# A change to a kernel

A Trainium2 kernel in Tile for eight cores. Each change is traced through the code before it is run; then its result is given, and at the end why.

## The inputs

From the reference program:

~~~python
D_MODEL = 1024
BATCH = 1
SEQ = 512
DEPTH = 1
N_MEM = 256
XATTN_HEADS = 4
XATTN_HEAD_DIM = D_MODEL // XATTN_HEADS
D_FF = 2816
GLA_HEADS = 4
GLA_DK = 64
GLA_DV = 128
GLA_KEY_W = GLA_HEADS * GLA_DK
GLA_VAL_W = GLA_HEADS * GLA_DV
GATE_RANK = 16
GATE_TAU = 16.0
CHUNK = 64
CONV_W = 512
CONV_K = 3
D_MIX = GLA_VAL_W + CONV_W
EPS = 1e-6
IN_SPLITS = (GLA_KEY_W, GLA_KEY_W, GLA_VAL_W, GLA_VAL_W, GATE_RANK, GATE_RANK,
             CONV_W, CONV_W, CONV_W)
D_IN = sum(IN_SPLITS)
kernel_name = "hybrid_gla_shortconv_macaron_memxattn"
_drawn_inputs = setup_float32
def setup_float32(seed: int = 0) -> dict:
    key = jax.random.key(0)
    ks = iter(jax.random.split(key, 40))
    def dense(shape, fan_in):
        return jax.random.normal(next(ks), shape, jnp.float32) * (fan_in ** -0.5)
    def gain(shape):
        return 1.0 + 0.02 * jax.random.normal(next(ks), shape, jnp.float32)
    def small(shape, scale=0.02, offset=0.0):
        return offset + scale * jax.random.normal(next(ks), shape, jnp.float32)
    L = DEPTH
    return {
        "x": jax.random.normal(next(ks), (BATCH, SEQ, D_MODEL), jnp.float32),
        "mem": jax.random.normal(next(ks), (BATCH, N_MEM, D_MODEL), jnp.float32),
        "ffn1_norm": gain((L, D_MODEL)),
        "ffn1_w_gate": dense((L, D_MODEL, D_FF), D_MODEL),
        "ffn1_w_up": dense((L, D_MODEL, D_FF), D_MODEL),
        "ffn1_w_down": dense((L, D_FF, D_MODEL), D_FF),
        "mix_norm": gain((L, D_MODEL)),
        "w_in": dense((L, D_MODEL, D_IN), D_MODEL),
        "gate_fwd_w": dense((L, GATE_RANK, GLA_KEY_W), GATE_RANK),
        "gate_fwd_b": small((L, GLA_KEY_W), 0.5, 1.0),
        "gate_bwd_w": dense((L, GATE_RANK, GLA_KEY_W), GATE_RANK),
        "gate_bwd_b": small((L, GLA_KEY_W), 0.5, 1.0),
        "gla_norm": gain((L, GLA_VAL_W)),
        "conv_w": dense((L, CONV_K, CONV_W), CONV_K),
        "conv_b": small((L, CONV_W)),
        "w_out": dense((L, D_MIX, D_MODEL), D_MIX),
        "xattn_norm": gain((L, D_MODEL)),
        "mem_norm": gain((L, D_MODEL)),
        "xattn_w_q": dense((L, D_MODEL, D_MODEL), D_MODEL),
        "xattn_w_kv": dense((L, D_MODEL, 2 * D_MODEL), D_MODEL),
        "xattn_w_o": dense((L, D_MODEL, D_MODEL), D_MODEL),
        "ffn2_norm": gain((L, D_MODEL)),
        "ffn2_w_gate": dense((L, D_MODEL, D_FF), D_MODEL),
        "ffn2_w_up": dense((L, D_MODEL, D_FF), D_MODEL),
        "ffn2_w_down": dense((L, D_FF, D_MODEL), D_FF),
        "final_norm": gain((D_MODEL,)),
    }
def setup_float32(seed=0):
    import zlib
    import numpy as np
    out = dict(_drawn_inputs(seed))
    spreads = {}
    factors = {'ffn1_norm': 4.826,
     'gate_bwd_w': 2.696,
     'gla_norm': 8.0,
     'conv_b': 5.562,
     'xattn_norm': 8.0,
     'mem_norm': 8.0,
     'ffn2_norm': 8.0,
     'final_norm': 2.805}
    for name, (base, spread) in spreads.items():
        noise = np.random.default_rng([zlib.crc32(name.encode()), seed]).standard_normal(out[name].shape)
        drawn = base * np.exp(spread * noise) if base else spread * noise
        out[name] = __import__('jax').numpy.asarray(drawn.astype(out[name].dtype))
    for name, factor in factors.items():
        out[name] = (out[name] * factor).astype(out[name].dtype)
    return out
def setup_inputs():
    return {k: jnp.asarray(v).astype(jnp.bfloat16) for k, v in setup_float32(0).items()}
~~~

## The kernel

This version passes the check below.

~~~python
import concourse.bass as bass
import concourse.masks as masks
from concourse import mybir
BF = mybir.dt.bfloat16
F32 = mybir.dt.float32
HF = mybir.dt.float16
AF = mybir.ActivationFunctionType
OP = mybir.AluOpType
GROUP = [list(range(8))]
EPS = 1e-6
XS = 1.0 / 16
NB, BT = 2, 256
FT = [(0, 128), (128, 128), (256, 96)]
def input_shard_spec():
    a = ("core_a", "core_b", "hbm")
    h = ("core_a", "core_b")
    return {
        "ffn1_w_gate": (None, None, a), "ffn1_w_up": (None, None, a), "ffn1_w_down": (None, None, a),
        "ffn2_w_gate": (None, None, a), "ffn2_w_up": (None, None, a), "ffn2_w_down": (None, None, a),
        "mix_norm": (None, a), "xattn_norm": (None, a), "ffn2_norm": (None, a), "final_norm": (a,),
        "gate_fwd_w": (None, None, h), "gate_bwd_w": (None, None, h),
        "gate_fwd_b": (None, h), "gate_bwd_b": (None, h),
        "gla_norm": (None, a), "conv_w": (None, None, a), "conv_b": (None, a),
        "w_out": (None, None, a), "xattn_w_q": (None, None, h), "xattn_w_o": (None, None, a),
    }
def kernel(tc, ins, outs):
    nc = tc.nc
    ET = mybir.EngineType
    with (
        tc.sbuf_pool(name="w", bufs=1) as wp,
        tc.sbuf_pool(name="t", bufs=2) as tp,
        tc.psum_pool(name="pa", bufs=6) as pa,
        tc.psum_pool(name="pb", bufs=2) as pb,
    ):
        with tc.manual_schedule(engines={ET.PE, ET.DVE, ET.Activation, ET.Pool, ET.SP}):
            _body(tc, nc, ins, outs, wp, tp, pa, pb)
def _body(tc, nc, ins, outs, wp, tp, pa, pb):
    V, S, P, G, Q = nc.vector, nc.scalar, nc.tensor, nc.gpsimd, nc.sync
    mm = P.matmul
    def W(shape, dt, name, tag=None, bufs=None):
        return wp.tile(shape, dt, name=name, tag=tag or name, bufs=bufs)
    def PA(name="pa"):
        return pa.tile([128, 512], F32, name=name, tag="pa")
    def PB(name="pb"):
        return pb.tile([128, 512], F32, name=name, tag="pb")
    def PBh(name="pbh"):
        return pb.tile([128, 1024], HF, name=name, tag="pb")
    def PAb(name="pab"):
        return pa.tile([128, 1024], BF, name=name, tag="pa")
    def PBb(name="pbb"):
        return pb.tile([128, 1024], BF, name=name, tag="pb")
    warm = W([128, 256], BF, "warm")
    V.memset(warm[:], 0.0)
    identb = W([128, 128], BF, "identb")
    masks.make_identity(nc, identb[:])
    rows = W([32, 128], BF, "rows")
    G.memset(rows[:], 0.0)
    rows8 = W([8, 128], BF, "rows8")
    S.dma_start(out=rows8[:], in_=ins["ffn1_norm"][0].rearrange("(k p) -> k p", p=128))
    S.preload_act_table_set("natural_log_exp_and_others")
    xn = [W([128, 2, 2, 512], BF, f"xn{b}") for b in range(NB)]
    xsrc = ins["x"][0].rearrange("(t p) d -> p t d", p=128)
    wgu = [[W([128, 8, 352], BF, f"w{c}0", f"w{c}") for c in "gu"]]
    wdn = [W([128, 24, 128], BF, "wdn0", "wdn")]
    def ld_gu(i, k):
        for c in range(2):
            ld_g(i, c, k)
    def ld_g(i, c, k):
        src = ins[f"ffn{i + 1}_w_{'up' if c else 'gate'}"][0].rearrange("(k p) n -> p k n", p=128)
        Q.dma_start(out=wgu[i][c][:, k:k + 4, :], in_=src[:, k:k + 4, :])
    def ld_dn(i):
        src = ins[f"ffn{i + 1}_w_down"][0].rearrange("(r q) n -> q r n", q=352)
        s01 = src[0:256].rearrange("(p f) r n -> p r f n", f=2)
        Q.dma_start(out=wdn[i][:, 0:16, :].rearrange("p (r f) n -> p r f n", f=2), in_=s01)
        Q.dma_start(out=wdn[i][0:96, 16:24, :], in_=src[256:352, :, :])
    for h in range(2):
        Q.dma_start(out=xn[0][:, h, :, :], in_=xsrc[:, 0:2, h * 512:(h + 1) * 512])
    ld_g(0, 0, 0)
    for h in range(2):
        Q.dma_start(out=xn[1][:, h, :, :], in_=xsrc[:, 2:4, h * 512:(h + 1) * 512])
    ld_g(0, 1, 0)
    ld_gu(0, 4)
    memn = W([128, 2, 2, 512], BF, "memn")
    ld_dn(0)
    for h in range(2):
        Q.dma_start(out=memn[:, h, :, :], in_=ins["mem"][0, :, h * 512:(h + 1) * 512].rearrange("(t p) d -> p t d", p=128))
    pid = Q.partition_id()
    hd = pid // 2
    wg2 = W([32, 2, 128], BF, "wg2")
    G.memset(wg2[:], 0.0)
    wi = W([128, 8, 544], BF, "wi")
    win = ins["w_in"][0].rearrange("(k p) n -> p k n", p=128)
    def ld(dst, off, n):
        Q.dma_start(out=wi[:, :, dst:dst + n], in_=win[:, :, bass.ds(off, n)])
    ld(384, 1536, 32)
    ld(256, 256 + hd * 64, 64)
    ld(320, 1568 + pid * 64, 64)
    ld(416, 512 + pid * 64, 64)
    Q.dma_start(out=rows[8:16, :], in_=ins["mem_norm"][0].rearrange("(k p) -> k p", p=128))
    Q.dma_start(out=rows[20:21, 0:64], in_=ins["gate_fwd_b"][:, :])
    Q.dma_start(out=rows[20:21, 64:128], in_=ins["gate_bwd_b"][:, :])
    Q.dma_start(out=rows[22:25, 64:128], in_=ins["conv_w"][0])
    ld(480, 576 + hd * 256 - pid * 64, 64)
    Q.dma_start(out=wg2[0:16, 0, 0:64], in_=ins["gate_fwd_w"][0])
    Q.dma_start(out=wg2[16:32, 1, 64:128], in_=ins["gate_bwd_w"][0])
    def pool_vectors():
        for i, nm in ((16, "mix_norm"), (17, "xattn_norm"), (18, "ffn2_norm")):
            G.dma_start(out=rows[i:i + 1, :], in_=ins[nm][:, :])
        G.dma_start(out=rows[19:20, :], in_=ins["final_norm"].rearrange("(a b) -> a b", a=1))
        G.dma_start(out=rows[21:22, 0:64], in_=ins["gla_norm"][:, :])
        G.dma_start(out=rows[21:22, 64:128], in_=ins["conv_b"][:, :])
    def mix_loads():
        V.memset(wi[0:1, 0, 128:129], 0.0)
        ld(128, hd * 64, 64)
        ld(192, 2592 + pid * 64, 64)
        ld(0, 1024 + pid * 64, 64)
        ld(64, 2080 + pid * 64, 64)
    wkv = W([128, 8, 512], BF, "wkv")
    wout = W([128, 8, 128], BF, "wout")
    wq = W([128, 8, 256], BF, "wq")
    wo = W([128, 8, 128], BF, "wo")
    def late_loads():
        V.memset(wkv[0:1, 0, 0:1], 0.0)
        kvs = ins["xattn_w_kv"][0].rearrange("(k p) n -> p k n", p=128)
        Q.dma_start(out=wkv[:, :, 0:256], in_=kvs[:, :, bass.ds(hd * 256, 256)])
        Q.dma_start(out=wkv[:, :, 256:512], in_=kvs[:, :, bass.ds(1024 + hd * 256, 256)])
    def later_loads():
        for i in range(2):
            Q.dma_start(out=wout[64 * i:64 * i + 64, :, :],
                        in_=ins["w_out"][0, 512 * i:512 * i + 512, :].rearrange("(r p) n -> p r n", p=64))
        Q.dma_start(out=wq[:], in_=ins["xattn_w_q"][0].rearrange("(k p) n -> p k n", p=128))
        Q.dma_start(out=wo[:].rearrange("p (h c) n -> p h c n", c=2),
                    in_=ins["xattn_w_o"][0].rearrange("(h p c) n -> p h c n", p=128, c=2))
    pidp = P.partition_id()
    jp = pidp % 2
    jv = V.partition_id() % 2
    ones = W([128, 128], BF, "ones")
    V.memset(ones[:], 1.0)
    onesh = W([128, 128], HF, "onesh")
    V.memset(onesh[:], 1.0)
    eps = W([128, 1], F32, "eps")
    V.memset(eps[:], EPS)
    epsx = W([128, 1], F32, "epsx")
    V.memset(epsx[:], EPS * XS * XS)
    c40 = W([128, 1], F32, "c40")
    V.memset(c40[:], 40.0)
    leig = W([128, 1], F32, "leig")
    V.memset(leig[:], -2.0794415416798357)
    ident = W([128, 128], HF, "ident")
    V.tensor_copy(ident[:], identb[:])
    carry = W([128, BT], F32, "carry")
    G.memset(carry[:], 1.0)
    G.memset(carry[:].rearrange("p (c t) -> p c t", t=64)[:, :, 0:1], 0.0)
    msk = W([128, 2, 128], BF, "msk")
    G.memset(msk[:], 1.0)
    G.affine_select(out=msk[:, 0, :], in_=msk[:, 0, :], compare_op=OP.is_ge, fill=0.0, base=0,
                    pattern=[[1, 128]], channel_multiplier=-1)
    G.affine_select(out=msk[:, 1, :], in_=msk[:, 1, :], compare_op=OP.is_ge, fill=0.0, base=0,
                    pattern=[[-1, 128]], channel_multiplier=1)
    G.memset(msk[0:64, 0, 64:128], 0.0)
    G.memset(msk[64:128, 1, 0:64], 0.0)
    g8 = W([128, 8], F32, "g8")
    gc = W([128, 32], F32, "gc")
    g8m = W([128, 8], F32, "g8m")
    gx = W([128, 4], F32, "gx")
    g3h = W([128, 1], F32, "g3h")
    xg3 = [W([128, BT], F32, f"xg3{b}") for b in range(NB)]
    def columns_first():
        ps = PBb()
        P.transpose(ps[:, 0:8], rows8[:], identb[0:8, 0:8])
        V.tensor_scalar(out=g8[:], in0=ps[:, 0:8], scalar1=XS, scalar2=None, op0=OP.mult)
    def columns_rest():
        ps = PBb()
        P.transpose(ps[:, 0:32], rows[:, :], identb[0:32, 0:32])
        V.tensor_copy(gc[:], ps[:, 0:32])
        V.tensor_scalar(out=gx[:], in0=gc[:, 16:20], scalar1=XS, scalar2=None, op0=OP.mult)
        V.tensor_scalar(out=g3h[:], in0=gc[:, 19:20], scalar1=0.5, scalar2=None, op0=OP.mult)
        V.tensor_scalar(out=g8m[:], in0=gc[:, 8:16], scalar1=XS, scalar2=None, op0=OP.mult)
    actg = [[W([m, 8, BT], HF, f"actg{f}{b}") for f, (o, m) in enumerate(FT)] for b in range(NB)]
    mixg = [W([128, 8, BT], HF, f"mixg{b}") for b in range(NB)]
    every = [[W([128, 8, BT], HF, f"ev{s}{b}") for b in range(NB)] for s in range(2)]
    ev8 = [[W([8, BT], BF, f"evq{s}{b}") for b in range(NB)] for s in range(2)]
    every += every
    ev8 += ev8
    evl = [[every[1][b][:].rearrange("p r f -> p (r f)")[:, t * 1024:(t + 1) * 1024].rearrange("p (r f) -> p r f", r=8)
            for t in range(2)] for b in range(NB)]
    evql = [[W([8, 128], BF, f"evql{b}{t}") for t in range(2)] for b in range(NB)]
    flat = lambda ll: [t[:] for l in ll for t in l]
    xT = [W([128, 8, BT], HF, f"xT{b}") for b in range(NB)]
    memT = W([128, 8, 256], HF, "memT")
    xres = [[W([128, BT], F32, f"xres{s}{b}", f"xres{b}", 2) for b in range(NB)] for s in range(4)]
    bc = {}
    col = {}
    def turn(src, h, ps):
        for k in range(4):
            for i in range(2):
                P.transpose(ps[:, (2 * k + i) * 128:(2 * k + i + 1) * 128], src[:, h, i, k * 128:(k + 1) * 128], identb[:])
        return ps
    def turned(ps, dst, g, h, act=False):
        if act:
            for k in range(4):
                S.activation(out=dst[:, 4 * h + k, :], in_=ps[:, k * BT:(k + 1) * BT], func=AF.Copy, scale=g[:, 4 * h + k:4 * h + k + 1])
            return
        V.tensor_tensor(out=dst[:, 4 * h:4 * h + 4, :], in0=ps[:].rearrange("p (k t) -> p k t", k=4),
                        in1=g[:, 4 * h:4 * h + 4].unsqueeze(2).to_broadcast([128, 4, BT]), op=OP.mult)
    def row_sums(src, t, ss):
        junk = tp.tile([128, 2, 512], BF, name="junk", tag="junk", bufs=1)
        S.activation(out=junk[:], in_=src[:, :, t, :], func=AF.Square, accum_out=ss[:, t % 2:t % 2 + 1])
    def rstd16(key, ss):
        l = tp.tile([128, 2], F32, name="ssl")
        S.activation(out=l[:], in_=ss[:], func=AF.Ln, scale=XS * XS / 1024, bias=epsx[:])
        c = W([128, 2], F32, f"col{key}")
        S.activation(out=c[:], in_=l[:], func=AF.Exp, scale=-0.5)
        col[key] = c
        return c
    dgs = {}
    def diag(key):
        dg = dgs[key] = tp.tile([128, 2, 128], HF, name="dg")
        for t in range(2):
            V.tensor_scalar(out=dg[:, t, :], in0=ident[:], scalar1=col[key][:, t:t + 1], scalar2=None, op0=OP.mult)
    def col_to_rows(key):
        ps = PB("bcx")
        mm(ps[:, 0:BT], onesh[:], dgs[key][:].rearrange("p a b -> p (a b)"), start=True, stop=True)
        bc[key] = W([128, BT], F32, f"bc{key}")
        S.copy(bc[key][:], ps[:, 0:BT])
    def residual_T():
        ps = PBb("res")
        off = (pidp // 4) * 1024 + (pidp % 4) * 128
        for b in range(NB):
            for t in range(2):
                P.transpose(ps[:, (2 * b + t) * 128:(2 * b + t + 1) * 128], xn[b][:].rearrange("p h t d -> p (h t d)")[:, bass.ds(off + t * 512, 128)], identb[:])
        return ps
    with tc.collective(
        replica_groups=GROUP, sems=36,
        shared_outs=flat(actg) + [t[:] for t in mixg] + flat(every[0:2]) + flat(ev8[0:2]) + flat(evql),
    ) as cc:
        nsem = [0]
        def send(dst, src, repeat):
            sem = cc.sems[nsem[0]]
            nsem[0] += 1
            inc = cc.remote_dma_broadcast_einops(dst, src, remote_sem=sem, repeat=repeat)
            cc.wait_inc(sem, inc, acquire=[dst])
        def gu_mm(i, rhs, f, c, ps, ks):
            o, m = FT[f]
            for k in ks:
                mm(ps[:m, 0:BT], wgu[i][c][:, k, f:256:2] if f < 2 else wgu[i][c][:, k, 256:352], rhs[:, k, :], start=k == 0, stop=k == 7)
        def gu_act(b, f, pg, pu, r):
            o, m = FT[f]
            gs = tp.tile([128, BT], F32, name="gs")
            V.tensor_tensor(out=gs[:m], in0=pg[:m, 0:BT], in1=r[:m, :], op=OP.mult)
            sil = tp.tile([128, BT], HF, name="sil")
            S.activation(out=sil[:m], in_=gs[:m], func=AF.Silu)
            act = tp.tile([128, BT], HF, name="act", bufs=4)
            V.scalar_tensor_tensor(out=act[:m], in0=pu[:m, 0:BT], scalar=XS, in1=sil[:m], op0=OP.mult, op1=OP.mult)
            send(actg[b][f][:], act[:m], "R p f -> S p R f")
        def gu(i, b, rhs, r, fs=range(3)):
            for f in fs:
                pg, pu = PA("pg"), PA("pu")
                gu_mm(i, rhs, f, 0, pg, range(8))
                gu_mm(i, rhs, f, 1, pu, range(8))
                gu_act(b, f, pg, pu, r)
        def down_mm(i, b, ps, fs=range(3), c0=0, c1=BT):
            for f in fs:
                o, m = FT[f]
                for R in range(8):
                    mm(ps[:, c0:c1], wdn[i][:m, 2 * R + f if f < 2 else 16 + R, :], actg[b][f][:, R, c0:c1],
                       start=f == 0 and R == 0, stop=f == 2 and R == 7)
            return ps
        def update(s, b, ps, scale, r, mid=None):
            y = ps[:, 0:BT]
            if r is not None:
                t = tp.tile([128, BT], F32, name="ybc")
                V.tensor_tensor(out=t[:], in0=y, in1=r[:], op=OP.mult)
                y = t[:]
            xnew = xres[s + 1][b]
            V.scalar_tensor_tensor(out=xnew[:], in0=y, scalar=scale, in1=xres[s][b][:], op0=OP.mult, op1=OP.add)
            sq = tp.tile([128, BT], BF, name="sq")
            S.activation(out=sq[:], in_=xnew[:], func=AF.Square)
            pay = tp.tile([128, BT], HF, name="pay")
            V.tensor_scalar(out=pay[:], in0=xnew[:], scalar1=gx[:, s:s + 1], scalar2=None, op0=OP.mult)
            send(every[s][b][:], pay[:], "R p f -> S p R f")
            if mid is not None:
                mid()
            pq = PB("ssq")
            mm(pq[0:1, 0:BT], ones[:, 0:1], sq[:], start=True, stop=True)
            sqr = tp.tile([1, BT], BF, name="sqr")
            V.tensor_copy(sqr[:], pq[0:1, 0:BT])
            send(ev8[s][b][:], sqr[:], "R p f -> S (R p) f")
        def last(b, t, ps, r, mid=None):
            sl = slice(t * 128, t * 128 + 128)
            y = tp.tile([128, 128], F32, name="ybc", tag="ybcl")
            V.tensor_tensor(out=y[:], in0=ps[:, sl], in1=r[:, sl], op=OP.mult)
            xgo = tp.tile([128, 128], HF, name="xgo")
            V.scalar_tensor_tensor(out=xgo[:], in0=y[:], scalar=g3h[:], in1=xg3[b][:, sl], op0=OP.mult, op1=OP.add)
            xnew = tp.tile([128, 128], F32, name="xlast")
            V.scalar_tensor_tensor(out=xnew[:], in0=y[:], scalar=0.5 / XS, in1=xres[3][b][:, sl], op0=OP.mult, op1=OP.add)
            sq = tp.tile([128, 128], BF, name="sql")
            S.activation(out=sq[:], in_=xnew[:], func=AF.Square)
            if mid is not None:
                mid()
            pt = PBh()
            P.transpose(pt[:, 0:128], xgo[:], ident[:])
            pay = tp.tile([128, 128], HF, name="payl")
            V.tensor_copy(pay[:], pt[:, 0:128])
            send(evl[b][t][:], pay[:], "R p f -> S p R f")
            pq = PB("ssq")
            mm(pq[0:1, 0:128], ones[:, 0:1], sq[:], start=True, stop=True)
            sqr = tp.tile([1, 128], BF, name="sqrl")
            V.tensor_copy(sqr[:], pq[0:1, 0:128])
            send(evql[b][t][:], sqr[:], "R p f -> S (R p) f")
        def final(b, t):
            ps = PB("rmsc")
            mm(ps[:, 0:1], evql[b][t][:], ones[0:8, 0:1], start=True, stop=True)
            l = tp.tile([128, 1], F32, name="rcl1")
            S.activation(out=l[:], in_=ps[:, 0:1], func=AF.Ln, scale=XS * XS / 1024, bias=epsx[:])
            c = tp.tile([128, 1], F32, name="rcf")
            S.activation(out=c[:], in_=l[:], func=AF.Exp, scale=-0.5)
            ot = tp.tile([128, 8, 128], BF, name="ot", bufs=4)
            src = evl[b][t]
            V.tensor_scalar(out=ot[:, 0:5, :], in0=src[:, 0:5, :], scalar1=c[:], scalar2=None, op0=OP.mult)
            S.activation(out=ot[:, 5:8, :], in_=src[:, 5:8, :], func=AF.Copy, scale=c[:])
            Q.dma_start(out=outs[0][0, b * BT + t * 128:b * BT + (t + 1) * 128, :], in_=ot[:].rearrange("p r d -> p (r d)"))
        def rms_rows(s, b):
            ps = PB("rms")
            mm(ps[:, 0:BT], ones[0:8, :], ev8[s][b][:], start=True, stop=True)
            l = tp.tile([128, BT], F32, name="rl")
            S.activation(out=l[:], in_=ps[:, 0:BT], func=AF.Ln, scale=XS * XS / 1024, bias=epsx[:])
            r = W([128, BT], F32, f"bc{s}{b}", f"bcs{b}", 2)
            S.activation(out=r[:], in_=l[:], func=AF.Exp, scale=-0.5)
            return r
        def rms_cols(s, b):
            ps = PB("rmsc")
            for t in range(2):
                mm(ps[:, t:t + 1], ev8[s][b][:, t * 128:(t + 1) * 128], ones[0:8, 0:1], start=True, stop=True)
            l = tp.tile([128, 2], F32, name="rcl")
            S.activation(out=l[:], in_=ps[:, 0:2], func=AF.Ln, scale=XS * XS / 1024, bias=epsx[:])
            c = W([128, 2], F32, f"rc{s}{b}")
            S.activation(out=c[:], in_=l[:], func=AF.Exp, scale=-0.5)
            return c
        sall = W([128, 8, 128], BF, "sall")
        G.memset(sall[:, 0, :], 0.0)
        qf = W([128, 512], BF, "qf")
        qb = W([128, 512], BF, "qb")
        G.memset(qf[64:128, :], 0.0)
        G.memset(qb[0:64, :], 0.0)
        kin = W([128, 512], BF, "kin")
        dec = W([128, 8], F32, "dec")
        decs = W([128, 8], F32, "decs")
        vt = W([128, 4, 128], HF, "vt")
        u = W([128, 514], HF, "u")
        G.memset(u[64:128, 0:1], 0.0)
        G.memset(u[64:128, 513:514], 0.0)
        pkn = W([128, 512], HF, "pkn")
        kTzs = [W([128, 2, 2, 128], BF, f"kTz{b}") for b in range(NB)]
        for b in range(NB):
            G.memset(kTzs[b][:], 0.0)
        rsl = W([128, 512], HF, "rsl")
        attm = W([128, 4, 2, 128], BF, "attm")
        mix = W([128, 512], HF, "mix")
        dcw = W([128, 3, 128], BF, "dcw")
        G.memset(u[0:64, :], 0.0)
        G.memset(dcw[:], 0.0)
        pool_vectors()
        dS = {}
        mx_ = {0: {}, 1: {}}
        def proj(ps, b, c, m, ks=range(8)):
            for k in ks:
                mm(ps[:m, 0:BT], wi[:, k, c:c + m], every[0][b][:, k, :], start=k == 0, stop=k == 7)
        def mix_z(b):
            d = mx_[b]
            r = d["bc"] = rms_rows(0, b)
            pz = PA("pz")
            proj(pz, b, 384, 32)
            d["zT"] = tp.tile([32, BT], HF, name="zT")
            V.tensor_tensor(out=d["zT"][:], in0=pz[0:32, 0:BT], in1=r[0:32, :], op=OP.mult)
        def mix_k(b, mid=None):
            d = mx_[b]
            pk = PA("pk")
            proj(pk, b, 256, 128, range(4))
            if mid is not None:
                mid()
            proj(pk, b, 256, 128, range(4, 8))
            d["pk"] = pk
        def mix_pkn(b):
            d = mx_[b]
            V.tensor_tensor(out=pkn[:, b * BT:b * BT + BT], in0=d["pk"][:, 0:BT], in1=d["bc"][:], op=OP.mult)
        def mix_gate(b):
            d = mx_[b]
            pG = PB("pG")
            mm(pG[:, 0:BT], wg2[:, 0, :], d["zT"][:], start=True, stop=False)
            mm(pG[:, 0:BT], wg2[:, 1, :], d["zT"][:, ::-1], start=False, stop=True)
            gb = gc[:, 20:21]
            e1 = tp.tile([128, BT], F32, name="e1")
            S.activation(out=e1[:], in_=pG[:, 0:BT], func=AF.Abs, bias=gb)
            S.activation(out=e1[:], in_=e1[:], func=AF.Exp, scale=-1.0)
            S.activation(out=e1[:], in_=e1[:], func=AF.Ln, bias=1.0)
            d["e1"], d["pG"] = e1, pG
        def mix_scan(b, mid=None):
            d = mx_[b]
            e1, pG = d["e1"], d["pG"]
            gb = gc[:, 20:21]
            g1 = tp.tile([128, BT], F32, name="g1")
            V.tensor_scalar(out=g1[:], in0=pG[:, 0:BT], scalar1=gb, scalar2=0.0, op0=OP.add, op1=OP.min)
            if mid is not None:
                mid()
            V.tensor_tensor(out=g1[:], in0=g1[:], in1=e1[:], op=OP.subtract)
            cum = d["cum"] = tp.tile([128, BT], F32, name="cum")
            V.tensor_tensor_scan(out=cum[:], data0=carry[:], data1=g1[:], initial=0.0, op0=OP.mult, op1=OP.add)
        def mix_em(b):
            d = mx_[b]
            em = d["em"] = tp.tile([128, BT], F32, name="em")
            S.activation(out=em[:], in_=d["cum"][:], func=AF.Exp, scale=-1.0 / 16)
            cch = d["cch"] = d["cum"][:].rearrange("p (c t) -> p c t", t=64)
            S.activation(out=dec[0:64, 4 * b:4 * b + 4], in_=cch[0:64, :, 63], func=AF.Exp, scale=1.0 / 16)
            S.activation(out=dec[64:128, 4 * b:4 * b + 4], in_=cch[64:128, ::-1, 63], func=AF.Exp, scale=1.0 / 16)
        def mix_ep(b):
            d = mx_[b]
            cch = d["cch"]
            ep = d["ep"] = tp.tile([128, BT], F32, name="ep")
            S.activation(out=ep[:], in_=d["cum"][:], func=AF.Exp, scale=1.0 / 16, bias=leig[:])
            S.activation(out=decs[0:64, 4 * b:4 * b + 4], in_=cch[0:64, :, 63], func=AF.Exp, scale=1.0 / 16)
            S.activation(out=decs[64:128, 4 - 4 * b:8 - 4 * b], in_=cch[64:128, :, 63], func=AF.Exp, scale=1.0 / 16)
        def mix_kin(b):
            d = mx_[b]
            cols = slice(b * BT, b * BT + BT)
            em = d["em"]
            G.tensor_tensor(out=kin[0:64, cols], in0=pkn[0:64, cols], in1=em[0:64, :], op=OP.mult)
            V.tensor_tensor(out=kin[64:128, cols], in0=pkn[0:64, cols], in1=em[64:128, ::-1], op=OP.mult)
        def mix_kst(b):
            d = mx_[b]
            cols = slice(b * BT, b * BT + BT)
            kst = d["kst"] = tp.tile([128, 4, 64], BF, name="kst")
            V.tensor_tensor(out=kst[:], in0=kin[:, cols].rearrange("p (c t) -> p c t", t=64),
                            in1=dec[:, 4 * b:4 * b + 4].unsqueeze(2).to_broadcast([128, 4, 64]), op=OP.mult)
        def mix_q(b):
            d = mx_[b]
            d["pq"] = PA("pq")
            proj(d["pq"], b, 128, 128)
        def mix_pqn(b):
            d = mx_[b]
            pq = d["pq"]
            d["pqn"] = tp.tile([128, BT], HF, name="pqn")
            V.tensor_tensor(out=d["pqn"][:], in0=pq[:, 0:BT], in1=d["bc"][:], op=OP.mult)
        def mix_qin(b):
            d = mx_[b]
            cols = slice(b * BT, b * BT + BT)
            G.tensor_tensor(out=qf[0:64, cols], in0=d["pqn"][0:64, :], in1=d["ep"][0:64, :], op=OP.mult)
            V.tensor_tensor(out=qb[64:128, cols], in0=d["pqn"][0:64, :], in1=d["ep"][64:128, ::-1], op=OP.mult)
        def mix_v(b):
            d = mx_[b]
            pv = PA("pv")
            for t in range(2):
                for k in range(8):
                    mm(pv[:, t * 128:(t + 1) * 128], every[0][b][:, k, t * 128:(t + 1) * 128], wi[:, k, 416:544], start=k == 0, stop=k == 7)
            d["pv"] = pv
        def mix_col(b):
            mx_[b]["col"] = rms_cols(0, b)
        def mix_vt(b):
            d = mx_[b]
            c, pv = d["col"], d["pv"]
            for t in range(2):
                n = 2 * b + t
                S.activation(out=vt[:, n, :], in_=pv[:, t * 128:(t + 1) * 128], func=AF.Copy, scale=c[:, t:t + 1])
        def mix_kT(b):
            d = mx_[b]
            pt = PBb("pt")
            for t in range(2):
                P.transpose(pt[:, t * 128:(t + 1) * 128], d["kst"][:, 2 * t:2 * t + 2, :].rearrange("p a b -> p (a b)"), identb[:])
            kTz = d["kT"] = kTzs[b]
            for e in range(2):
                sl = slice(64 * e, 64 * e + 64)
                S.copy(kTz[sl, :, e, :], pt[sl, 0:256].rearrange("p (t k) -> p t k", t=2))
        def mix_dS(b):
            d = mx_[b]
            for n in range(4 * b, 4 * b + 4):
                t, e = n % 4 // 2, n % 2
                for lanes, i in ((slice(0, 64), n), (slice(64, 128), 7 - n)):
                    if i // 4 not in dS:
                        dS[i // 4] = PA("pS")
                    mm(dS[i // 4][lanes, i % 4 * 128:(i % 4 + 1) * 128], d["kT"][:, t, e, lanes], vt[:, 2 * b + t, :], start=True, stop=True)
        def mix_att(b):
            d = mx_[b]
            pat = PA("pat")
            for e, qx in ((0, qf), (1, qb)):
                for t in range(2):
                    sl = slice(b * BT + t * 128, b * BT + (t + 1) * 128)
                    mm(pat[:, (2 * t + e) * 128:(2 * t + e + 1) * 128], kin[:, sl], qx[:, sl], start=True, stop=True)
            d["pat"] = pat
        def mix_attm(b):
            pat = mx_[b]["pat"]
            V.tensor_tensor(out=attm[:, 2 * b:2 * b + 2, :, :], in0=pat[:].rearrange("p (t e c) -> p t e c", t=2, e=2),
                            in1=msk[:].unsqueeze(1).to_broadcast([128, 2, 2, 128]), op=OP.mult)
        def mix_r(b):
            d = mx_[b]
            c0 = b * BT
            cols = slice(c0, c0 + BT)
            pr = d["pr"] = PA("pr")
            proj(pr, b, 0, 128)
        def mix_rcg(b):
            d = mx_[b]
            pr = d["pr"]
            c0 = b * BT
            rcg = d["rcg"] = tp.tile([128, BT], HF, name="rcg")
            V.tensor_tensor(out=rcg[:], in0=pr[:, 0:BT], in1=d["bc"][:], op=OP.mult)
            G.tensor_tensor(out=u[64:128, 1 + c0:1 + c0 + BT], in0=rcg[64:128, :], in1=d["pqn"][64:128, :], op=OP.mult)
        def mix_clamp(b):
            rcg = mx_[b]["rcg"]
            e2 = mx_[b]["e2"] = tp.tile([64, BT], F32, name="e2")
            S.activation(out=e2[:], in_=rcg[0:64, :], func=AF.Relu, bias=c40[0:64, :])
        def mix_silu(b):
            rcg, e2 = mx_[b]["rcg"], mx_[b]["e2"]
            S.activation(out=e2[:], in_=e2[:], func=AF.Exp, scale=-1.0, bias=c40[0:64, :])
            S.activation(out=e2[:], in_=e2[:], func=AF.Ln, bias=1.0)
            e3 = tp.tile([64, BT], HF, name="e3")
            S.activation(out=e3[:], in_=e2[:], func=AF.Exp, scale=-1.0)
            mx_[b]["e3"] = e3
        def mix_rsl(b):
            rcg, e3 = mx_[b]["rcg"], mx_[b]["e3"]
            G.tensor_tensor(out=rsl[0:64, b * BT:b * BT + BT], in0=rcg[0:64, :], in1=e3[:], op=OP.mult)
        def states(lo, hi):
            for i in range(lo, hi):
                V.scalar_tensor_tensor(out=sall[:, i + 1, :], in0=sall[:, i, :], scalar=decs[:, i:i + 1],
                                       in1=dS[i // 4][:, i % 4 * 128:(i % 4 + 1) * 128], op0=OP.mult, op1=OP.add)
        def conv_w():
            for i in range(3):
                V.tensor_scalar(out=dcw[64:128, i, 64:128], in0=identb[64:128, 64:128], scalar1=gc[64:128, 22 + i:23 + i], scalar2=None, op0=OP.mult)
        def conv():
            pc = PB("pc")
            for i in range(3):
                mm(pc[:], dcw[:, i, :], u[:, i:i + 512], start=i == 0, stop=i == 2)
            V.scalar_tensor_tensor(out=mix[64:128, :], in0=pc[64:128, :], scalar=gc[64:128, 21:22], in1=pkn[64:128, :], op0=OP.add, op1=OP.mult)
        def mix_av(b):
            d = mx_[b]
            po = d["po"] = PA("po")
            for t in range(2):
                n = 2 * b + t
                o = po[:, t * 128:(t + 1) * 128]
                mm(o, vt[:, n, :], attm[:, n, 0, :], start=True, stop=False)
                mm(o, vt[:, n, :], attm[:, n, 1, :], start=False, stop=False)
                for e in range(2):
                    ch = 2 * n + e
                    oc = po[:, t * 128 + e * 64:t * 128 + (e + 1) * 64]
                    sl = slice(ch * 64, (ch + 1) * 64)
                    mm(oc, sall[:, ch, :], qf[:, sl], start=False, stop=False)
                    mm(oc, sall[:, 7 - ch, :], qb[:, sl], start=False, stop=e == 1)
        def mix_norm(b):
            d = mx_[b]
            c0 = b * BT
            po = d["po"]
            sq = tp.tile([128, BT], BF, name="sqo")
            S.activation(out=sq[:], in_=po[:, 0:BT], func=AF.Square)
            pn = PB("pn")
            mm(pn[:, 0:BT], ones[:], sq[:], start=True, stop=True)
            a1 = tp.tile([64, BT], F32, name="a1")
            V.scalar_tensor_tensor(out=a1[:], in0=po[0:64, 0:BT], scalar=gc[0:64, 21:22], in1=rsl[0:64, c0:c0 + BT], op0=OP.mult, op1=OP.mult)
            l = tp.tile([128, BT], F32, name="rl")
            S.activation(out=l[0:64, :], in_=pn[0:64, 0:BT], func=AF.Ln, scale=1.0 / 128, bias=eps[0:64, :])
            S.activation(out=l[0:64, :], in_=l[0:64, :], func=AF.Exp, scale=-0.5)
            V.tensor_tensor(out=mix[0:64, c0:c0 + BT], in0=a1[:], in1=l[0:64, :], op=OP.mult)
            send(mixg[b][:], mix[:, c0:c0 + BT], "R p f -> S p R f")
        def mix_out(b):
            ps = PA("pw")
            for R in range(8):
                mm(ps[:, 0:BT], wout[:, R, :], mixg[b][:, R, :], start=R == 0, stop=R == 7)
            return ps
        kTm = W([128, 2, 256], HF, "kTm")
        vm = W([128, 2, 256], HF, "vm")
        def mem_rms():
            ss = W([128, 2], F32, "ssm")
            for t in range(2):
                row_sums(memn, t, ss)
            rstd16("m", ss)
        def mem_k(c):
            ps = PB("pkm")
            for k in range(8):
                mm(ps[:, 0:256], wkv[:, k, c * 128:(c + 1) * 128], memT[:, k, :], start=k == 0, stop=k == 7)
            V.tensor_tensor(out=kTm[:, c, :], in0=ps[:, 0:256], in1=bc["m"][:], op=OP.mult)
        def mem_v(c):
            ps = PB("pvm")
            for k in range(8):
                mm(ps[:, 0:256], memT[:, k, c * 128:(c + 1) * 128], wkv[:, k, 256:512], start=k == 0, stop=k == 7)
            return lambda: S.activation(out=vm[:, c, :], in_=ps[:, 0:256], func=AF.Copy, scale=col["m"][:, c:c + 1])
        xa = {0: {}, 1: {}}
        def xa_q(b):
            d = xa[b]
            hT = every[1][b]
            r = d["r"] = rms_rows(1, b)
            pq = d["pq"] = PA("pq2")
            for c in range(2):
                for k in range(8):
                    mm(pq[:, c * 128:(c + 1) * 128], wq[:, k, c * 128:(c + 1) * 128], hT[:, k, bass.ds(jp * 128, 128)], start=k == 0, stop=k == 7)
        def xa_qT(b):
            d = xa[b]
            pq, r = d["pq"], d["r"]
            d["qT"] = tp.tile([128, 2, 128], HF, name="qT")
            V.tensor_tensor(out=d["qT"][:], in0=pq[:, 0:256].rearrange("p (c t) -> p c t", c=2),
                            in1=r[:, bass.ds(jv * 128, 128)].unsqueeze(1).to_broadcast([128, 2, 128]), op=OP.mult)
        def xa_s(b):
            d = xa[b]
            psc = PB("psc")
            for c in range(2):
                mm(psc[:, 0:256], d["qT"][:, c, :], kTm[:, c, :], start=c == 0, stop=c == 1)
            mx = tp.tile([128, 1], F32, name="mx")
            V.reduce_max(mx[:], psc[:, 0:256], axis=mybir.AxisListType.X)
            V.tensor_scalar(out=mx[:], in0=mx[:], scalar1=-1.0 / 16, scalar2=None, op0=OP.mult)
            d["pr"] = tp.tile([128, 256], HF, name="pr")
            d["sm"] = tp.tile([128, 1], F32, name="sm")
            S.activation(out=d["pr"][:], in_=psc[:, 0:256], func=AF.Exp, scale=1.0 / 16, bias=mx[:], accum_out=d["sm"][:])
        def xa_p(b):
            d = xa[b]
            V.reciprocal(d["sm"][:], d["sm"][:])
            V.tensor_scalar(out=d["pr"][:], in0=d["pr"][:], scalar1=d["sm"][:], scalar2=None, op0=OP.mult)
        def xa_v(b):
            d = xa[b]
            pt = PBh("pt2")
            for c in range(2):
                P.transpose(pt[:, c * 128:(c + 1) * 128], d["pr"][:, c * 128:(c + 1) * 128], ident[:])
            pT = d["pT"] = tp.tile([128, 2, 128], HF, name="pT")
            V.tensor_copy(pT[:].rearrange("p a b -> p (a b)"), pt[:, 0:256])
        def xa_o(b):
            pT = xa[b]["pT"]
            po = PA("po2")
            for c in range(2):
                for m in range(2):
                    mm(po[:, c * 128:(c + 1) * 128], vm[:, m, c::2], pT[:, m, :], start=m == 0, stop=m == 1)
            oT = tp.tile([128, 2, 128], HF, name="oT")
            S.copy(oT[:].rearrange("p a b -> p (a b)"), po[:, 0:256])
            send(mixg[b][:], oT[:].rearrange("p c t -> p (c t)"), "R p f -> S p R f")
        def xa_out(b):
            ps = PA("px")
            for h in range(4):
                for c in range(2):
                    mm(ps[:, 0:BT], wo[:, 2 * h + c, :], mixg[b][:, 2 * h:2 * h + 2, c * 128:(c + 1) * 128],
                       start=h == 0 and c == 0, stop=h == 3 and c == 1)
            return ps
        def heat(n):
            wps = PA("warm")
            for i in range(n):
                mm(wps[:, 0:256], warm[:, 0:128], warm[:], start=True, stop=True)
        heat(7)
        ssx = [W([128, 2], F32, f"ssx{b}") for b in range(NB)]
        p0 = turn(xn[0], 0, PBb())
        columns_first()
        p1 = turn(xn[0], 1, PBb())
        for k in range(0, 4, 2):
            V.tensor_tensor(out=xT[0][:, k:k + 2, :], in0=p0[:, k * BT:(k + 2) * BT].rearrange("p (k t) -> p k t", k=2),
                            in1=g8[:, k:k + 2].unsqueeze(2).to_broadcast([128, 2, BT]), op=OP.mult)
        turned(p1, xT[0], g8, 1)
        for b in range(NB):
            row_sums(xn[b], 0, ssx[b])
            row_sums(xn[b], 1, ssx[b])
            rstd16(f"x{b}", ssx[b])
        S.preload_act_table_set("silu_and_others")
        heat(3)
        pgu = []
        for f in range(3):
            pgu.append((PA("pg"), PA("pu")))
        for k in range(4):
            for f in range(3):
                gu_mm(0, xT[0], f, 0, pgu[f][0], (k,))
        diag("x0")
        turned(turn(xn[1], 0, PBb()), xT[1], g8, 0)
        for f in range(3):
            gu_mm(0, xT[0], f, 1, pgu[f][1], range(4))
        col_to_rows("x0")
        for f in range(2):
            gu_mm(0, xT[0], f, 0, pgu[f][0], range(4, 8))
        turned(turn(xn[1], 1, PBb()), xT[1], g8, 1)
        diag("x1")
        for f in range(3):
            if f == 2:
                gu_mm(0, xT[0], f, 0, pgu[f][0], range(4, 8))
            gu_mm(0, xT[0], f, 1, pgu[f][1], range(4, 8))
            gu_act(0, f, pgu[f][0], pgu[f][1], bc["x0"])
        col_to_rows("x1")
        pres = residual_T()
        gu(0, 1, xT[1], bc["x1"], (0,))
        for b in range(NB):
            V.tensor_copy(xres[0][b][:], pres[:, b * BT:(b + 1) * BT])
        gu(0, 1, xT[1], bc["x1"], (1,))
        gu(0, 1, xT[1], bc["x1"], (2,))
        columns_rest()
        conv_w()
        S.preload_act_table_set("natural_log_exp_and_others")
        mem_rms()
        pd0, pd1 = PA("pd"), PA("pd")
        down_mm(0, 0, pd0)
        update(0, 0, pd0, 0.5 / XS, bc["x0"], lambda: down_mm(0, 1, pd1, (0, 1)))
        down_mm(0, 1, pd1, (2,))
        m0 = turn(memn, 0, PAb())
        update(0, 1, pd1, 0.5 / XS, bc["x1"], lambda: mix_z(0))
        m1 = turn(memn, 1, PAb())
        mix_loads()
        turned(m0, memT, g8m, 0)
        diag("m")
        late_loads()
        wgu.append([W([128, 8, 352], BF, f"w{c}1", f"w{c}") for c in "gu"])
        wdn.append(W([128, 24, 128], BF, "wdn1", "wdn"))
        later_loads()
        ld_gu(1, 0)
        ld_gu(1, 4)
        ld_dn(1)
        mix_k(0)
        mix_pkn(0)
        turned(m1, memT, g8m, 1, True)
        mix_gate(0)
        mix_v(0)
        mix_scan(0)
        mix_z(1)
        mix_em(0)
        mix_kin(0)
        mix_kst(0)
        mix_k(1, lambda: mix_gate(1))
        mix_ep(0)
        mix_col(0)
        mix_q(0)
        mix_scan(1, lambda: mix_pqn(0))
        mix_em(1)
        mix_qin(0)
        mix_pkn(1)
        mix_v(1)
        mix_vt(0)
        mix_kT(0)
        mix_r(0)
        mix_kin(1)
        mix_kst(1)
        mix_col(1)
        mix_vt(1)
        mix_kT(1)
        mix_ep(1)
        mix_dS(0)
        mix_att(0)
        mix_rcg(0)
        mix_clamp(0)
        mix_silu(0)
        mix_attm(0)
        mix_q(1)
        mix_dS(1)
        mix_r(1)
        mix_pqn(1)
        states(0, 2)
        mix_qin(1)
        mix_att(1)
        states(2, 4)
        mix_rcg(1)
        mix_clamp(1)
        mix_silu(1)
        states(4, 5)
        mix_attm(1)
        states(5, 7)
        mix_rsl(1)
        mix_rsl(0)
        col_to_rows("m")
        conv()
        mem_k(0)
        mix_av(1)
        mix_av(0)
        mix_norm(1)
        mix_norm(0)
        mem_v(0)()
        mem_k(1)
        pw1 = mix_out(1)
        v1 = mem_v(1)
        update(1, 1, pw1, 1.0, None)
        v1()
        update(1, 0, mix_out(0), 1.0, None, lambda: (heat(2), xa_q(1), xa_qT(1)))
        xa_s(1)
        xa_q(0)
        xa_p(1)
        xa_v(1)
        heat(3)
        xa_o(1)
        xa_qT(0)
        xa_s(0)
        heat(6)
        xa_p(0)
        xa_v(0)
        px1 = xa_out(1)
        heat(4)
        update(2, 1, px1, 1.0, None)
        xa_o(0)
        heat(6)
        px0 = xa_out(0)
        pg, pu = PA("pg"), PA("pu")
        update(2, 0, px0, 1.0, None, lambda: gu_mm(1, every[2][1], 0, 0, pg, range(8)))
        r1 = rms_rows(2, 1)
        gu_mm(1, every[2][1], 0, 1, pu, range(8))
        r0 = rms_rows(2, 0)
        S.preload_act_table_set("silu_and_others")
        gu_act(1, 0, pg, pu, r1)
        gu(1, 1, every[2][1], r1, (1, 2))
        for b in range(NB):
            V.tensor_scalar(out=xg3[b][:], in0=xres[3][b][:], scalar1=gx[:, 3:4], scalar2=None, op0=OP.mult)
        gu(1, 0, every[2][0], r0)
        S.preload_act_table_set("natural_log_exp_and_others")
        parts = [(b, t) for b in (1, 0) for t in range(2)]
        pds = [down_mm(1, 1, PA("pd"), c0=0, c1=128)]
        def next_down(i):
            if i < 4:
                b, t = parts[i]
                pds.append(down_mm(1, b, PA("pd"), c0=t * 128, c1=t * 128 + 128))
        for i, (b, t) in enumerate(parts):
            last(b, t, pds[i], r1 if b else r0, lambda: next_down(i + 1))
            if i == 1:
                final(*parts[0])
        for b, t in parts[1:]:
            final(b, t)
~~~

## The check

Each version is built for the chip and then run in the instruction-level simulator with its race detector on. The run must end, and the outputs must be finite and agree with the reference within bounds. A version can fail by a data race, a semaphore race, a deadlock, NaN or inf, wrong values, a read of memory that it has not written, or a refusal by the build. The simulator fills memory that was never written with NaN and refuses most reads of bytes that still belong to an earlier tile. Tile gives a tile its slot at its first write; tiles of one tag take their slots in the order in which the code first writes them, while other ready work may be reordered; a deadlock over slots is found when the kernel is built. The race detector takes semaphore waits and drains, with what follows from them, as order. Queue order serves between TensorE's matmuls and transposes, except in the row-tile case below; on another engine it does not order a compute instruction's write after an earlier compute instruction's read, whatever the distance. It also counts as data races, when nothing orders them, two engines on one PSUM bank and 32-partition quadrant, reads included; two matmuls from different row tiles of one tiling mode into one bank and quadrant; and two Pool instructions in which different Q7 cores both read or both write the same 16 partitions, the cores being counted from each operand's start partition. A wait on an engine's compute instruction covers its earlier compute instructions. Most reads of SBUF or PSUM bytes last written under another tensor's name are refused, padding included.

## Change 1, to the kernel above

~~~diff
--- before.py
+++ after.py
@@ -136,6 +136,8 @@
     jv = V.partition_id() % 2
     ones = W([128, 128], BF, "ones")
     V.memset(ones[:], 1.0)
+    quarter = W([8, 128], BF, "quarter")
+    V.memset(quarter[:], XS * XS / 1024)
     onesh = W([128, 128], HF, "onesh")
     V.memset(onesh[:], 1.0)
     eps = W([128, 1], F32, "eps")
@@ -328,6 +330,14 @@
             r = W([128, BT], F32, f"bc{s}{b}", f"bcs{b}", 2)
             S.activation(out=r[:], in_=l[:], func=AF.Exp, scale=-0.5)
             return r
+        def rms_rows_pool(s, b):
+            ps = PB("rms")
+            mm(ps[:, 0:BT], quarter[0:8, :], ev8[s][b][:], start=True, stop=True)
+            l = tp.tile([128, BT], F32, name="rl")
+            V.tensor_scalar(out=l[:], in0=ps[:, 0:BT], scalar1=EPS * XS * XS, scalar2=None, op0=OP.add)
+            r = W([128, BT], F32, f"bc{s}{b}", f"bcs{b}", 2)
+            G.tensor_scalar(out=r[:], in0=l[:], scalar1=-0.5, scalar2=None, op0=OP.pow)
+            return r
         def rms_cols(s, b):
             ps = PB("rmsc")
             for t in range(2):
@@ -574,19 +584,21 @@
             ps = PB("pkm")
             for k in range(8):
                 mm(ps[:, 0:256], wkv[:, k, c * 128:(c + 1) * 128], memT[:, k, :], start=k == 0, stop=k == 7)
-            V.tensor_tensor(out=kTm[:, c, :], in0=ps[:, 0:256], in1=bc["m"][:], op=OP.mult)
+            return lambda: V.tensor_tensor(out=kTm[:, c, :], in0=ps[:, 0:256], in1=bc["m"][:], op=OP.mult)
         def mem_v(c):
             ps = PB("pvm")
             for k in range(8):
                 mm(ps[:, 0:256], memT[:, k, c * 128:(c + 1) * 128], wkv[:, k, 256:512], start=k == 0, stop=k == 7)
             return lambda: S.activation(out=vm[:, c, :], in_=ps[:, 0:256], func=AF.Copy, scale=col["m"][:, c:c + 1])
         xa = {0: {}, 1: {}}
-        def xa_q(b):
+        def xa_q(b, cs=(0, 1)):
             d = xa[b]
             hT = every[1][b]
-            r = d["r"] = rms_rows(1, b)
-            pq = d["pq"] = PA("pq2")
-            for c in range(2):
+            if 0 in cs:
+                d["r"] = rms_rows(1, b)
+                d["pq"] = PA("pq2")
+            pq = d["pq"]
+            for c in cs:
                 for k in range(8):
                     mm(pq[:, c * 128:(c + 1) * 128], wq[:, k, c * 128:(c + 1) * 128], hT[:, k, bass.ds(jp * 128, 128)], start=k == 0, stop=k == 7)
         def xa_qT(b):
@@ -713,63 +725,62 @@
         mix_k(1, lambda: mix_gate(1))
         mix_ep(0)
         mix_col(0)
+        mix_vt(0)
         mix_q(0)
         mix_scan(1, lambda: mix_pqn(0))
-        mix_em(1)
         mix_qin(0)
         mix_pkn(1)
         mix_v(1)
-        mix_vt(0)
+        col_to_rows("m")
         mix_kT(0)
+        mix_em(1)
         mix_r(0)
         mix_kin(1)
         mix_kst(1)
+        mix_dS(0)
+        mix_att(0)
         mix_col(1)
         mix_vt(1)
+        mix_ep(1)
+        mix_rcg(0)
+        mix_attm(0)
+        mix_q(1)
         mix_kT(1)
-        mix_ep(1)
-        mix_dS(0)
-        mix_att(0)
-        mix_rcg(0)
         mix_clamp(0)
         mix_silu(0)
-        mix_attm(0)
-        mix_q(1)
+        mix_pqn(1)
+        mix_r(1)
+        mix_qin(1)
+        mix_rcg(1)
         mix_dS(1)
-        mix_r(1)
-        mix_pqn(1)
+        mix_att(1)
         states(0, 2)
-        mix_qin(1)
-        mix_att(1)
-        states(2, 4)
-        mix_rcg(1)
+        mix_attm(1)
+        states(2, 7)
         mix_clamp(1)
         mix_silu(1)
-        states(4, 5)
-        mix_attm(1)
-        states(5, 7)
         mix_rsl(1)
         mix_rsl(0)
-        col_to_rows("m")
+        mk0 = mem_k(0)
         conv()
-        mem_k(0)
+        mk0()
         mix_av(1)
         mix_av(0)
         mix_norm(1)
         mix_norm(0)
         mem_v(0)()
-        mem_k(1)
+        mem_k(1)()
         pw1 = mix_out(1)
         v1 = mem_v(1)
         update(1, 1, pw1, 1.0, None)
         v1()
         update(1, 0, mix_out(0), 1.0, None, lambda: (heat(2), xa_q(1), xa_qT(1)))
         xa_s(1)
-        xa_q(0)
+        xa_q(0, (0,))
         xa_p(1)
         xa_v(1)
-        heat(3)
         xa_o(1)
+        xa_q(0, (1,))
         xa_qT(0)
         xa_s(0)
         heat(6)
@@ -779,16 +790,17 @@
         heat(4)
         update(2, 1, px1, 1.0, None)
         xa_o(0)
-        heat(6)
+        heat(8)
+        pg, pu = PA("pg"), PA("pu")
+        gu_mm(1, every[2][1], 0, 0, pg, range(8))
+        r1 = rms_rows(2, 1)
+        S.preload_act_table_set("silu_and_others")
+        gu_mm(1, every[2][1], 0, 1, pu, range(8))
         px0 = xa_out(0)
-        pg, pu = PA("pg"), PA("pu")
-        update(2, 0, px0, 1.0, None, lambda: gu_mm(1, every[2][1], 0, 0, pg, range(8)))
-        r1 = rms_rows(2, 1)
-        gu_mm(1, every[2][1], 0, 1, pu, range(8))
-        r0 = rms_rows(2, 0)
-        S.preload_act_table_set("silu_and_others")
         gu_act(1, 0, pg, pu, r1)
-        gu(1, 1, every[2][1], r1, (1, 2))
+        update(2, 0, px0, 1.0, None, lambda: gu(1, 1, every[2][1], r1, (1,)))
+        gu(1, 1, every[2][1], r1, (2,))
+        r0 = rms_rows_pool(2, 0)
         for b in range(NB):
             V.tensor_scalar(out=xg3[b][:], in0=xres[3][b][:], scalar1=gx[:, 3:4], scalar2=None, op0=OP.mult)
         gu(1, 0, every[2][0], r0)
@@ -801,7 +813,7 @@
                 pds.append(down_mm(1, b, PA("pd"), c0=t * 128, c1=t * 128 + 128))
         for i, (b, t) in enumerate(parts):
             last(b, t, pds[i], r1 if b else r0, lambda: next_down(i + 1))
-            if i == 1:
+            if i == 2:
                 final(*parts[0])
         for b, t in parts[1:]:
             final(b, t)
~~~

### Trace

1. Hunks, in order.
 - `quarter` [8,128] BF, V memset to `XS * XS / 1024`: 256 B per partition.
 - `rms_rows_pool`: a PB bank, `rl`, `bcs{b}`; V add, then Pool `pow`.
 - `mem_k` returns its V read of PSUM as a lambda; `xa_q` takes `cs`.
 - Mixer calls reordered: `mix_vt(0)`, `col_to_rows("m")`, `mix_em(1)`, `mix_dS(0)`, `mix_att(0)`, `mix_kT(1)`, `mix_clamp`, `states(2, 7)`.
 - `mem_k(0)` is split around `conv()`; `heat(3)` is removed; `xa_q(0)` is split by c.
 - `gu_mm` of ffn2 on block 1 now precedes `px0`; `gu(...,(1,))` becomes the mid of `update(2,0)`; `r0` comes from the Pool form.
 - `final(*parts[0])` is called at i == 2.

2. Does `quarter` hold its value, and is the matmul legal? 1/256/1024 = 2^-18, a power of two and so exact in bf16. K = 8 rows from partition 0, output 128 x 256 fp32 = 1 KiB, inside one bank. PSUM then holds sum·2^-18.

3. Is the new formula the old one? Old: exp(-0.5·ln(sum·XS²/1024 + EPS·XS²)). New: V adds `EPS * XS * XS`, then Pool raises to -0.5. Algebraically the same, with everything after the matmul in fp32.

4. Operand rules for `rms_rows_pool`. PSUM is read by V only. Pool reads `l` and writes `r`, both SBUF; the Trainium skill states under its PSUM page that GpSimd cannot touch PSUM, and here it does not. All operands start at partition 0 with 128 rows, so Q7 core k stays on its own 16 partitions. Whether Pool accepts `OP.pow` the Trainium skill does not say; no printed line refuses it.

5. Space. The w pool adds to about 154,528 B (actg 24,576, every 16,384, w gate/up 11,264, wi 8,704, wkv, mixg, xT and xn 8,192 each, and the rest). The t pool adds to about 52,608 B (e1, g1, cum, em and ep 10,240; ot 8,192; others). The sum 207,136 plus 256 is 207,392 B, against about 208 KiB = 212,992. The sum still fits.

6. Can the reordered mixer run out of the six `pa` slots? Every engine follows the written order, so it suffices to count tiles with reads still to come. At `mix_v(1)`: pq0 was read by `mix_pqn(0)` inside `mix_scan(1)`, pk1 by `mix_pkn(1)`, and pv0 by the moved `mix_vt(0)`; live is pv1. Then pr0, two `pS` (n = 0 takes i = 0 and i = 7, so both banks open in `mix_dS(0)`) and pat0 make 5. `mix_vt(1)`, `mix_rcg(0)` and `mix_attm(0)` then free three before `mix_q(1)`: pS0, pS1, pq1 = 3. `mix_pqn(1)` precedes `mix_r(1)`, and `mix_rcg(1)` precedes pat1. The peak is 5 of 6.

7. The `pb` pair. pG1 opens in `mix_gate(1)` and is read last in `mix_scan(1)`; only `mix_col(0)` falls between: 2. `col_to_rows("m")` follows the scan and its S copy frees it. `mk0 = mem_k(0)` holds pkm while `conv()` uses pc: 2, pc is read inside `conv`, then `mk0()` frees pkm. `mem_v(1)` across `update(1,1)`: 2. No third tile waits on a later read.

8. Producers before consumers in the new order.
 - `mix_vt(0)` follows `mix_col(0)` and `mix_v(0)`.
 - `mix_kin(1)` follows `mix_em(1)`, which also sets `cch` for `mix_ep(1)`.
 - `mix_dS(0)` follows `mix_vt(0)` and `mix_kT(0)`; `mix_att(0)` follows `mix_qin(0)`.
 - `mix_qin(1)` follows `mix_pqn(1)` and `mix_ep(1)`.
 - `mix_dS(1)` follows `mix_kT(1)` and `mix_vt(1)`; `states(0, 2)` follows it and both `mix_ep` calls, which fill all of `decs`.
 - `mk0()` needs `bc["m"]`, now written much earlier, from `dgs["m"]`, made by `diag("m")` before the mixer.
 All hold.

9. `mix_dS(1)` writes into the banks `mix_dS(0)` filled. n = 4 puts lanes 0-63 into pS1 and lanes 64-127 into i = 3 of pS0; each matmul is a lone start/stop group, and the first block took the opposite quadrants. Cleared bits do not erase data, so the earlier values survive.

10. `xa_q(0, (0,))` then `(1,)`: pq stays open over `xa_v(1)` and `xa_o(1)`. The c = 1 start clears the bank's bits after c = 0 has finished accumulating; columns 0:128 keep their data. `d["r"]` and `d["pq"]` are set in the first call. Live `pa`: pq and po2. The `heat(3)` taken out carried no wait on which others rest.

11. Does the early `gu_mm(1, every[2][1], ...)` block PE in a cross-core circle? It waits for block 1 from all cores, sent in `update(2, 1, px1, ...)`, which stands before `xa_o(0)`, and `xa_o(0)` before the matmul. No send it needs is behind it; `px0` needs mixg[0], already sent by every core. No circle.

12. Semaphores: `nsem` advances once per `send`. The order changes (actg[1][0], then pay, actg[1][1], sqr), identically on all cores, and the number of sends is as before, each with its own semaphore.

13. Do remote writes now arrive too early? actg[1][0] goes out after every core's every[2][1] has arrived; each of those follows px1, behind that core's `down_mm(0,1)` on PE. The skill's TensorE page has matmuls completing in program order, so the old reads are done. evl in every[1][0] waits on all cores' actg[0], produced after both parts of `xa_q(0)`. Covered.

14. `update(2,0)` with gu as mid: px0 is read by V before the mid; pg and pu are freed by the earlier `gu_act`. sq and pay have two slots, unused by gu. `act` has four. Square while silu is loaded: at worst another table load is placed.

15. `final(*parts[0])` after the third `last`: evl and evql are separate per (b, t), so nothing is overwritten meanwhile; PB use inside each call ends with its own read.

16. Weighing: no order, slot or value fault was found. The riskiest new access is the Pool write of `r` by `pow`; `l` is SBUF fp32 written by V just before, with the dependency tracked. The open point is builder acceptance of that op on Pool. A pass is forecast.

Verdict before the run: it passes the check (chance of passing: 87 in 100).

### Result

The version was refused by the build.

~~~text
AssertionError: tensor_scalar on nc.gpsimd: op0=pow and op1=bypass must each be one of bypass, add, subtract, mult, max, min, is_equal, is_gt, is_ge, is_le, is_lt, the Pool engine's TENSOR_SCALAR op set (neuron-cc: NCC_IXCG966 "Instruction engine check failed (Pool)"; a bit-vector op pair is a Vector-engine-only form there, NCC_IBIR766). not_equal and the bit-vector ops run on nc.vector.tensor_scalar; divide, pow, mod and abs_max on neither engine's tensor_scalar
~~~

## Trying a fix

The message says that `nc.gpsimd.tensor_scalar` refuses `op0=pow` (`op1=bypass` is allowed), because Pool's `tensor_scalar` takes only bypass, add, subtract, mult, max, min and the comparisons listed, and that `pow` is on neither engine's `tensor_scalar`. The only such line is `G.tensor_scalar(out=r[:], in0=l[:], scalar1=-0.5, ... op0=OP.pow)` in `rms_rows_pool`, added by the change; moving it to `V` would be refused too. A repair should give l to the power -0.5 without Ln and Exp, since `rms_rows` there would bring their table between two Silu groups. Newton steps y = y(1.5 - 0.5·l·y²) need only mult and add. The start y = 2/(1 + l) has l·y² at most 1 for every positive l, so they rise to the root and cannot diverge.

~~~diff
--- before.py
+++ after.py
@@ -337,5 +337,12 @@
             V.tensor_scalar(out=l[:], in0=ps[:, 0:BT], scalar1=EPS * XS * XS, scalar2=None, op0=OP.add)
             r = W([128, BT], F32, f"bc{s}{b}", f"bcs{b}", 2)
-            G.tensor_scalar(out=r[:], in0=l[:], scalar1=-0.5, scalar2=None, op0=OP.pow)
+            V.tensor_scalar(out=r[:], in0=l[:], scalar1=0.5, scalar2=0.5, op0=OP.mult, op1=OP.add)
+            V.reciprocal(r[:], r[:])
+            t = tp.tile([128, BT], F32, name="ybc")
+            for _ in range(5):
+                G.tensor_tensor(out=t[:], in0=r[:], in1=r[:], op=OP.mult)
+                G.tensor_tensor(out=t[:], in0=t[:], in1=l[:], op=OP.mult)
+                G.tensor_scalar(out=t[:], in0=t[:], scalar1=-0.5, scalar2=1.5, op0=OP.mult, op1=OP.add)
+                G.tensor_tensor(out=r[:], in0=r[:], in1=t[:], op=OP.mult)
             return r
         def rms_cols(s, b):
~~~

Every Pool op in `rms_rows_pool` is now mult or add on SBUF from partition 0. For l between 1/16 and 16, y·sqrt(l) starts at 0.47 or more and goes 0.65, 0.84, 0.97, 0.9985, then 1 within about 0.00001; the residual's mean square over 256 should lie well inside. The scratch shares the `ybc` slots, so no space is added. What remains is a fault in the reordered calls that the refusal hid. Chance of passing: 85 in 100.

The patched version passed the check.

The run confirms that the build accepts the mult and add steps and that the values agree; the patched version was not run on a chip. The patch cures the fault and keeps the work off the activation tables, giving up one power instruction for twenty on Pool and two on Vector. At l = 16 the forecast's "0.97, 0.9985" should read 0.964, 0.998. The steps could also be written on Vector; no run here shows that.

## Why change 1 failed

An ALU op is legal only if its engine's instruction form takes it, whatever the operands, order or slots. The rule comes from the build's check of the call. Before the change no line used `pow`: `rms_rows` has ScalarE compute the inverse root through `Ln` and `Exp` activations, and Pool arithmetic used only `mult`. The patched version does not use `pow` either.

On a chip. The build refuses this version, so no program exists and nothing reaches a chip.

The trace in hindsight. Step 4 stopped short. It reached the exact instruction and wrote "no printed line refuses it", and so treated the absence of a refusal as acceptance. Step 16 named the same point as open, yet a pass was forecast. The printed code did hold a warning: every other Pool arithmetic call is `G.tensor_tensor` with `op=OP.mult`, and no other `tensor_scalar` on any engine uses `pow`, so the passing kernel offered no precedent. That is a sign, not proof; the op list itself appears only in the message.

Step 11 holds: `update(2, 1, px1, ...)` and `xa_o(0)` stand before the matmul. The sum of squares for `r1`, which the step had no need to mention, is a second send in the same `update` and also stands before its read.

Step 5's space totals were estimates that decided nothing here.

To carry over. When a change puts a new ALU op on an engine, check the op against the set that the engine takes in that instruction form: `pow` is refused in `tensor_scalar` on Pool and on Vector alike, while an inverse root built from `mult` and `add` passed.
